# A change to a kernel

A Trainium2 kernel in Tile for eight cores. Each change is traced through the code before it is run; then its result is given, and at the end why.

## The inputs

From the reference program:

~~~python
D_MODEL = 1024
BATCH = 1
SEQ = 512
DEPTH = 2
GRID_W = 64
Q_BLOCK = 128
ROPE_THETA = 10000.0
EPS = 1e-6
N_HEADS_A = 8
N_KV_A = 2
GROUP_A = N_HEADS_A // N_KV_A
HEAD_DIM_A = 64
WIDTH_A = N_HEADS_A * HEAD_DIM_A
N_HEADS_B = 8
Q_LORA = 384
KV_LORA = 256
QK_NOPE = 64
QK_ROPE = 32
V_DIM_B = 64
WIDTH_B = N_HEADS_B * V_DIM_B
IN_SIZES = (WIDTH_A, N_KV_A * HEAD_DIM_A, N_KV_A * HEAD_DIM_A, Q_LORA, KV_LORA, QK_ROPE, D_MODEL, D_MODEL)
IN_COLS = sum(IN_SIZES)
N_MOD = 6
N_EXPERTS = 16
N_GROUPS = 4
EXPERTS_PER_GROUP = N_EXPERTS // N_GROUPS
TOP_K = 2
D_EXPERT = 512
MOE_BLOCK = 128
kernel_name = "hybrid_gqa_mla_grouped_moe_encoder"
_drawn_inputs = setup_float32
def setup_float32(seed: int = 0) -> dict:
    key = jax.random.key(0)
    ks = jax.random.split(key, 22)
    f32 = jnp.float32
    nrm = lambda k, shape, s: jax.random.normal(k, shape, f32) * s
    gain = lambda k, shape: 1.0 + 0.01 * jax.random.normal(k, shape, f32)
    return {
        "x": nrm(ks[0], (BATCH, SEQ, D_MODEL), 1.0),
        "c": nrm(ks[1], (BATCH, D_MODEL), 1.0),
        "w_ada": nrm(ks[2], (DEPTH, D_MODEL, N_MOD * D_MODEL), 0.5 * D_MODEL ** -0.5),
        "b_ada": nrm(ks[3], (DEPTH, N_MOD * D_MODEL), 0.01),
        "norm1": gain(ks[4], (DEPTH, D_MODEL)),
        "w_in": nrm(ks[5], (DEPTH, D_MODEL, IN_COLS), D_MODEL ** -0.5),
        "q_norm_a": gain(ks[6], (DEPTH, HEAD_DIM_A)),
        "k_norm_a": gain(ks[7], (DEPTH, HEAD_DIM_A)),
        "q_a_norm": gain(ks[8], (DEPTH, Q_LORA)),
        "kv_norm": gain(ks[9], (DEPTH, KV_LORA)),
        "w_q_b": nrm(ks[10], (DEPTH, Q_LORA, N_HEADS_B * (QK_NOPE + QK_ROPE)), Q_LORA ** -0.5),
        "w_kv_b": nrm(ks[11], (DEPTH, KV_LORA, N_HEADS_B * (QK_NOPE + V_DIM_B)), KV_LORA ** -0.5),
        "w_proj_a": nrm(ks[12], (DEPTH, WIDTH_A, D_MODEL), WIDTH_A ** -0.5),
        "w_proj_b": nrm(ks[13], (DEPTH, WIDTH_B, D_MODEL), WIDTH_B ** -0.5),
        "w_o": nrm(ks[14], (DEPTH, D_MODEL, D_MODEL), D_MODEL ** -0.5),
        "norm2": gain(ks[15], (DEPTH, D_MODEL)),
        "w_router": nrm(ks[16], (D_MODEL, N_EXPERTS), D_MODEL ** -0.5),
        "router_bias": nrm(ks[17], (N_EXPERTS,), 0.01),
        "w1": nrm(ks[18], (DEPTH, N_EXPERTS, D_MODEL, D_EXPERT), D_MODEL ** -0.5),
        "w3": nrm(ks[19], (DEPTH, N_EXPERTS, D_MODEL, D_EXPERT), D_MODEL ** -0.5),
        "w2": nrm(ks[20], (DEPTH, N_EXPERTS, D_EXPERT, D_MODEL), D_EXPERT ** -0.5),
        "norm_f": gain(ks[21], (D_MODEL,)),
    }
def setup_float32(seed=0):
    import zlib
    import numpy as np
    out = dict(_drawn_inputs(seed))
    spreads = {}
    factors = {'norm1': 5.885,
     'q_norm_a': 8.0,
     'k_norm_a': 8.0,
     'q_a_norm': 8.0,
     'kv_norm': 8.0,
     'norm_f': 5.486}
    for name, (base, spread) in spreads.items():
        noise = np.random.default_rng([zlib.crc32(name.encode()), seed]).standard_normal(out[name].shape)
        drawn = base * np.exp(spread * noise) if base else spread * noise
        out[name] = __import__('jax').numpy.asarray(drawn.astype(out[name].dtype))
    for name, factor in factors.items():
        out[name] = (out[name] * factor).astype(out[name].dtype)
    return out
def setup_inputs():
    return {k: jnp.asarray(v).astype(jnp.bfloat16) for k, v in setup_float32(0).items()}
~~~

## The kernel

This version passes the check below. Parts that the changes do not touch are left out, as marked.

~~~python
import numpy as np
import concourse.bass as bass
from concourse import mybir
BF, F16, F32, F32R = mybir.dt.bfloat16, mybir.dt.float16, mybir.dt.float32, mybir.dt.float32r
ALU, ACT, AX = mybir.AluOpType, mybir.ActivationFunctionType, mybir.AxisListType
G8 = [list(range(8))]
C8 = ("core_a", "core_b", "hbm")
EPS = 1e-6
def input_shard_spec():
    return {
        "x": (None, C8, None), "c": (None, C8), "w_ada": (None, C8, None),
        "w1": (None, C8, None, None), "w3": (None, C8, None, None), "w2": (None, C8, None, None),
    }
def rope_tables():
    row = np.repeat(np.arange(8, dtype=np.float32), 64)
    col = np.tile(np.arange(64, dtype=np.float32), 8)
    def cs(rot):
# ... lines 18 to 20 left out
        return np.cos(ang).T.astype(np.float32), np.sin(ang).T.astype(np.float32)
    ca, sa = cs(64)
    cb, sb = cs(32)
    ta = np.concatenate([ca, ca, -sa, sa], 0)
    tbr = np.concatenate([cb, cb, -sb, sb], 0)
    tb = np.concatenate([np.ones((64, 512), np.float32), tbr], 0) * np.float32(96.0 ** -0.5)
    tk = np.ascontiguousarray(tbr.reshape(64, 8, 64).transpose(1, 0, 2))
    return ta, tb.astype(np.float32), tk
def kernel(tc, ins, outs):
    nc = tc.nc
    out = outs[0]
    V, S, P, T, Y = nc.vector, nc.scalar, nc.gpsimd, nc.tensor, nc.sync
# ... lines 33 to 35 left out
        for j in range(2):
            sel_np[r, 2 * r + j, j, :] = 1.0
    d_ta = nc.inline_tensor(ta_np, name="ropea")
    d_tb = nc.inline_tensor(tb_np, name="ropeb")
    d_tk = nc.inline_tensor(tk_np, name="ropek")
    d_sel = nc.inline_tensor(sel_np, name="expsel")
    d_id = nc.inline_tensor(np.eye(128, dtype=np.float32), name="ident")
    pid = Y.partition_id()
    with tc.sbuf_pool(name="const", bufs=1) as cst, tc.sbuf_pool(name="wt", bufs=1) as wt, \
            tc.sbuf_pool(name="act", bufs=1) as act, tc.sbuf_pool(name="tmp", bufs=2) as tmp, \
# ... lines 46 to 132 stand in the diff
        V.tensor_copy(idh[:], id32[:])
        ones32 = cst.tile([128, 128], F32, name="ones32")
        V.memset(ones32[:], 1.0)
        ones = cst.tile([128, 128], F32R, name="ones")
        V.tensor_copy(ones[:], ones32[:])
        epsc = cst.tile([128, 1], F32, name="epsc")
# ... lines 139 to 147 stand in the diff
        rb32 = cst.tile([64, 16], F32, name="rb32")
        P.tensor_copy(rb32[:], rb[:])
        xT = act.tile([128, 8, 64], F32, name="xT")
        pt = bank((128, 8, 64), BF)
        for k in range(8):
            T.transpose(pt[:, k, :], xr[:, k * 128:(k + 1) * 128], idb[0:64, 0:64])
        V.tensor_copy(xT[:], pt[:])
        vec1 = cst.tile([128, 96], F32, name="vec1")
        pt = bank((128, 96), BF)
        T.transpose(pt[:], vr1[:], idb[0:96, 0:96])
        V.tensor_copy(vec1[:], pt[:])
        vec2 = cst.tile([128, 54], F32, name="vec2")
        pt = bank((128, 54), BF)
        T.transpose(pt[:], vr2[:], idb[0:54, 0:54])
        V.tensor_copy(vec2[:], pt[:])
        c32 = cst.tile([128, 1], F32, name="c32")
        V.tensor_copy(c32[:], crow[:])
        cth = cst.tile([128, 1], F32, name="cth")
        S.activation(cth[:], c32[:], ACT.Tanh, scale=0.5)
        cs = cst.tile([128, 1], F32, name="cs")
        V.scalar_tensor_tensor(cs[:], cth[:], 1.0, c32[:], ALU.add, ALU.mult)
        V.tensor_scalar(cs[:], cs[:], 0.5, None, ALU.mult)
        c2 = cst.tile([128, 2], F16, name="c2")
# ... lines 171 to 177 stand in the diff
                T.matmul(pm[:, j, :], wada[:, g // 48, (g % 48) * 128:(g % 48 + 1) * 128], c2[:], start=True, stop=True)
# ... lines 179 to 185 stand in the diff
        def mv(l, m):
            return mod[:, l * 48 + m * 8:l * 48 + m * 8 + 8]
        def norm_scale(nvec, sc, name):
            a = cst.tile([128, 8], F32, name=name)
            V.scalar_tensor_tensor(a[:], sc, 1.0, nvec, ALU.add, ALU.mult)
            return a
        def rstd_of(dst, src, inv_n):
            S.activation(dst, src, ACT.Ln, scale=inv_n, bias=epsc[:][0:dst.shape[0]])
            S.activation(dst, dst, ACT.Exp, scale=-0.5)
        def newton(r, v, inv_n, tag):
            t = tmp.tile([128, r.free_size()], F32, name="nw" + tag, tag=tag, bufs=5 if tag == "f2k" else 1)[0:r.shape[0]]
            if len(r.shape) == 3:
                t = t.rearrange("p (a b) -> p a b", a=r.shape[1])
            V.tensor_tensor(t, r, r, ALU.mult)
            V.tensor_tensor(t, t, v, ALU.mult)
# ... lines 201 to 206 stand in the diff
            for k in range(8):
# ... lines 208 to 214 stand in the diff
                    V.tensor_scalar(h[:, k, :], h[:, k, :], A[:, k:k + 1], None, ALU.mult)
# ... lines 216 to 223 stand in the diff
            h = layer_norm(A1, mv(l, 0))
            hl = act.tile([128, 2, 8, 64], F16, name="hl")
            V.tensor_copy(hl[:, 0], h[:])
# ... lines 227 to 233 stand in the diff
                for k in range(8):
                    for i in range(nt):
                        T.matmul(pl[0:m, s, :], w["lat"][:, k, s * 128:s * 128 + m], hl[:, i, k, :],
                                 start=(k == 0 and i == 0), stop=(k == 7 and i == nt - 1))
            FS, on = (F32, ones32) if two else (F32R, ones)
            sql = tmp.tile([128, 5, 64], F32, name="sql", bufs=1)[:].bitcast(FS)
            S.activation(sql, pl[:, 0:5, :], ACT.Square)
            latg = tmp.tile([128, 5, 64], F32, name="latg", bufs=1)
            for s in range(5):
                col = 44 + l * 3 + s if s < 3 else 50 + l * 2 + s - 3
                V.tensor_scalar(latg[:, s, :], pl[:, s, :], vec2[:, col:col + 1], None, ALU.mult)
            krp = tmp.tile([64, 64], F32, name="krp")
            V.tensor_tensor(krp[:], pl[0:64, 5, :], tkb[:], ALU.mult)
            pst = bank((128, 2, 64))
            for s in range(3):
                T.matmul(pst[:, 0, :], on[:], sql[:, s, :], start=(s == 0), stop=(s == 2))
            for s in range(2):
                T.matmul(pst[:, 1, :], on[:], sql[:, 3 + s, :], start=(s == 0), stop=(s == 1))
            rl = tmp.tile([128, 2, 64], F32, name="rl")
            S.activation(rl[:, 0, :], pst[:, 0, :], ACT.Ln, scale=1.0 / 384, bias=epsc[:])
            S.activation(rl[:, 1, :], pst[:, 1, :], ACT.Ln, scale=1.0 / 256, bias=epsc[:])
            S.activation(rl[:], rl[:], ACT.Exp, scale=-0.5)
            if two:
                newton(rl[:, 0], pst[:, 0], 1.0 / 384, "nwl")
                newton(rl[:, 1], pst[:, 1], 1.0 / 256, "nwl")
            V.tensor_tensor(latg[:, 0:3], latg[:, 0:3], rl[:, 0:1, :].to_broadcast([128, 3, 64]), ALU.mult)
            V.tensor_tensor(latg[:, 3:5], latg[:, 3:5], rl[:, 1:2, :].to_broadcast([128, 2, 64]), ALU.mult)
            ls = act.tile([128, 2, 6, 64], F16, name="ls")[:, 0:nt]
            P.memset(ls[0:64, :, 5, :], 0.0)
            kr = tmp.tile([32, 64], F32, name="kr")
            V.tensor_tensor(kr[:], krp[0:32], krp[32:64], ALU.add)
            V.tensor_copy(ls[:, 0, 0:5], latg[:])
            for q in (64, 96):
                V.tensor_copy(ls[q:q + 32, 0, 5, :], kr[:])
            if two:
                V.tensor_tensor(ls[:, 1, 0:5], latg[:], ls[:, 0, 0:5], ALU.subtract)
                krh = tmp.tile([32, 64], F16, name="krh")
                V.tensor_copy(krh[:], kr[:])
# ... lines 272 to 278 stand in the diff
                    for k in range(8):
                        T.matmul(b[:], wt_[:, k, :] if cols is None else wt_[:, k, cols, :], hT[i][:, k, :],
                                 start=(i == 0 and k == 0), stop=(i == nt - 1 and k == 7))
                return b
            def split(dst_hi, dst_lo, src):
# ... lines 284 to 326 stand in the diff
                for j in range(nt):
# ... lines 328 to 372 stand in the diff
                for k in range(3):
                    T.matmul(pqb[:], w["qb"][:, k, :], latT[:, i, k, :], start=(n == 0), stop=(n == 3 * nt - 1))
                    n += 1
            qb32 = tmp.tile([128, 512], F32, name="prk", tag="f2k", bufs=5)
            V.tensor_tensor(qb32[:], pqb[:], tb[:], ALU.mult)
            qb = [act.tile([128, 512], F16, name=f"qb{i}") for i in range(nt)]
            split(qb[0][:], qb[1][:] if two else None, qb32[:])
            pkb = bank((64, 512))
            n = 0
            for i in range(nt):
                for k in range(2):
                    T.matmul(pkb[:], w["kvb"][:, k, 0:64], latT[:, i, 3 + k, :], start=(n == 0), stop=(n == 2 * nt - 1))
                    n += 1
            kb = [act.tile([128, 512], F16, name=f"kb{i}") for i in range(nt)]
            split(kb[0][0:64], kb[1][0:64] if two else None, pkb[:])
            for i in range(nt):
                P.tensor_copy(kb[i][64:128], latT[64:128, i, 5, :])
            pvb = bank((128, 4, 64))
            for i in range(4):
                n = 0
                for j in range(nt):
                    for k in range(2):
# ... lines 395 to 419 stand in the diff
                for r in range(8):
                    for i in range(nt):
                        st = dict(start=(n == 0), stop=(n == 8 * nt - 1))
                        T.matmul(ya[:, m, :], w["p"][0:64, r, m * 128:(m + 1) * 128], orc[0:64, r, i, :], **st)
                        T.matmul(yb[:, m, :], w["p"][64:128, r, m * 128:(m + 1) * 128], orc[64:128, r, i, :], **st)
                        n += 1
            u = tmp.tile([128, 8, 64], F32, name="mu", tag="f2k", bufs=5)
            v = tmp.tile([128, 8, 64], F32, name="mvv", tag="f2k", bufs=5)
            V.scalar_tensor_tensor(u[:], gr[:, :, 0, :], 1.0, ya[:], ALU.add, ALU.mult)
            V.scalar_tensor_tensor(v[:], gr[:, :, 1, :], 1.0, yb[:], ALU.add, ALU.mult)
            V.tensor_tensor(u[:], u[:], v[:], ALU.add)
            mh = [act.tile([128, 8, 64], F16, name=f"mh{i}") for i in range(nt)]
            split(mh[0][:], mh[1][:] if two else None, u[:])
            g1 = cst.tile([128, 8], F32, name=f"g1_{l}")
            V.tensor_scalar(g1[:], mv(l, 2), 0.5, None, ALU.mult)
            po = bank((128, 8, 64))
            for m in range(8):
                n = 0
                for k in range(8):
                    for i in range(nt):
                        T.matmul(po[:, m, :], w["o"][:, k, m * 128:(m + 1) * 128], mh[i][:, k, :], start=(n == 0), stop=(n == 8 * nt - 1))
# ... lines 441 to 453 stand in the diff
            sm = lambda shape, nm: tmp.tile([64] + list(shape), F32, name="r_" + nm)
            sc = sm([16], "sc")
            S.activation(sc[:], pr[:], ACT.Tanh, scale=0.5)
            V.tensor_scalar(sc[:], sc[:], 0.5, 0.5, ALU.mult, ALU.add)
            bi = sm([4, 4], "bi")
            V.tensor_tensor(bi[:].rearrange("p g e -> p (g e)"), sc[:], rb32[:], ALU.add)
            hi, lo = sm([4, 2], "hi"), sm([4, 2], "lo")
            V.tensor_tensor(hi[:], bi[:, :, 0:2], bi[:, :, 2:4], ALU.max)
            V.tensor_tensor(lo[:], bi[:, :, 0:2], bi[:, :, 2:4], ALU.min)
            t1, s2, l2 = sm([4], "t1"), sm([4], "s2"), sm([4], "l2")
# ... lines 464 to 467 left out
            V.tensor_tensor(t1[:], t1[:], s2[:], ALU.add)
            gm = sm([1], "gm")
            V.tensor_reduce(gm[:], t1[:], AX.X, ALU.max)
            pen = sm([4], "pen")
            V.tensor_scalar(pen[:], t1[:], gm[:], 1.0, ALU.is_ge, ALU.subtract)
            V.tensor_scalar(pen[:], pen[:], 1e9, None, ALU.mult)
            mk = sm([4, 4], "mk")
            V.tensor_tensor(mk[:], bi[:], pen[:][:, :, None].to_broadcast([64, 4, 4]), ALU.add)
# ... lines 476 to 479 left out
            V.scalar_tensor_tensor(gt[:], mk2, t8[:, 1:2], sc[:], ALU.is_ge, ALU.mult)
            gsum = sm([1], "gsum")
            V.tensor_reduce(gsum[:], gt[:], AX.X, ALU.add)
            V.reciprocal(gsum[:], gsum[:])
            V.tensor_scalar(gt[:], gt[:], gsum[:], 0.5, ALU.mult, ALU.mult)
            pg = bank((16, 64))
            T.transpose(pg[:], gt[:], id32[0:64, 0:64])
# ... lines 487 to 489 left out
            exch([(gT[:].rearrange("e (r t) -> e r t", t=64), gl[:], dict(repeat="R e t -> S e R t"))])
            ac = act.tile([128, 8, 512], F16, name="hT1")
            for e in range(2):
                w1, w3, _ = ew[e]
                pge = bank()
                T.matmul(pge[:], sel[:, e, :], gT[:], start=True, stop=True)
                gb = tmp.tile([128, 512], F32, name="gb", tag="f2k", bufs=5)
                S.activation(gb[:], pge[:], ACT.Copy)
                for m in range(4):
                    h1, h3 = bank(), bank()
                    for ww, hh in ((w1, h1), (w3, h3)):
                        for k in range(8):
                            T.matmul(hh[:], ww[:, k, m * 128:(m + 1) * 128], hT[:, k, :], start=(k == 0), stop=(k == 7))
                    th = tmp.tile([128, 512], F32, name="th", tag="f2k", bufs=5)
                    S.activation(th[:], h1[:], ACT.Tanh, scale=0.5)
                    V.scalar_tensor_tensor(th[:], th[:], 1.0, h1[:], ALU.add, ALU.mult)
                    V.tensor_tensor(th[:], th[:], gb[:], ALU.mult)
                    V.tensor_tensor(ac[:, e * 4 + m, :], th[:], h3[:], ALU.mult)
            ys = act.tile([128, 2, 6, 512], F16, name="latT")[:].rearrange("p i s t -> p (i s) t")[:, 0:8]
            for m in range(8):
                py = bank()
                for e in range(2):
                    for k in range(4):
                        T.matmul(py[:], ew[e][2][:, k, m * 128:(m + 1) * 128], ac[:, e * 4 + k, :], start=(e == 0 and k == 0), stop=(e == 1 and k == 3))
                if m % 2:
                    S.activation(ys[:, m, :], py[:], ACT.Copy)
# ... lines 516 to 536 stand in the diff
        tm = act.tile([64, 8, 128], BF, name="tm")
        pt = bank((64, 8, 128), BF)
        for k in range(8):
            T.transpose(pt[:, k, :], hb[:, k, :], idb[:])
        V.tensor_copy(tm[:], pt[:])
        og = wt.tile([128, 8, 1024], BF, name="wp")[0:64]
        exch([(og[:], tm[:].rearrange("p a b -> p (a b)"), dict(repeat="R p c -> S p R c"))])
        Y.dma_start(out=out[0].rearrange("(r t) d -> t r d", t=64), in_=og[:])
~~~

## The check

Each version is built for the chip and then run in the instruction-level simulator with its race detector on. The run must end, and the outputs must be finite and agree with the reference within bounds. A version can fail by a data race, a semaphore race, a deadlock, NaN or inf, wrong values, a read of memory that it has not written, or a refusal by the build. The simulator fills memory that was never written with NaN and refuses most reads of bytes that still belong to an earlier tile. Tile gives a tile its slot at its first write; tiles of one tag take their slots in the order in which the code first writes them, while other ready work may be reordered; a deadlock over slots is found when the kernel is built. The race detector takes semaphore waits and drains, with what follows from them, as order. Queue order serves between TensorE's matmuls and transposes, except in the row-tile case below; on another engine it does not order a compute instruction's write after an earlier compute instruction's read, whatever the distance. It also counts as data races, when nothing orders them, two engines on one PSUM bank and 32-partition quadrant, reads included; two matmuls from different row tiles of one tiling mode into one bank and quadrant; and two Pool instructions in which different Q7 cores both read or both write the same 16 partitions, the cores being counted from each operand's start partition. A wait on an engine's compute instruction covers its earlier compute instructions. Most reads of SBUF or PSUM bytes last written under another tensor's name are refused, padding included.

## Change 1, to the kernel above

~~~diff
--- before.py
+++ after.py
@@ -46,87 +46,97 @@
             tc.psum_pool(name="ps", bufs=8) as ps:
         def bank(shape=(128, 512), dt=F32):
             return ps.tile(list(shape), dt, name="bank", tag="bank")
-        def exch(pairs):
+        marks = {}
+        def exch(pairs, mark=None):
             with tc.collective(replica_groups=G8, shared_outs=[o for o, _, _ in pairs], sems=len(pairs)) as cc:
+                waits = []
                 for (o, i, kw), sem in zip(pairs, cc.sems):
-                    inc = cc.remote_dma_broadcast_einops(o, i, remote_sem=sem, **kw)
+                    waits.append((sem, cc.remote_dma_broadcast_einops(o, i, remote_sem=sem, **kw), o))
+                if mark:
+                    marks[mark] = cc.last_trigger
+                for sem, inc, o in waits:
                     cc.wait_inc(sem, inc, acquire=[o])
-        S.preload_act_table_set("natural_log_exp_and_others")
+        def load(dst, src, after=None, eng=None):
+            i = (eng or Y).dma_start(out=dst, in_=src)
+            if after:
+                tc.add_manual_dep(i.ins, marks[after].ins.name,
+                                  mybir.DependencyInfo(mybir.DependencyClass.Sync, mybir.DependencyReason.DATA))
+        LNEXP, EXPTANH = "natural_log_exp_and_others", "exp_and_others"
+        S.preload_act_table_set(EXPTANH)
         xr = cst.tile([64, 1024], BF, name="xr")
         Y.dma_start(out=xr[:], in_=ins["x"][0])
         crow = cst.tile([128, 1], BF, name="crow")
-        Y.dma_start(out=crow[:], in_=ins["c"].rearrange("o p -> p o"))
+        S.dma_start(out=crow[:], in_=ins["c"].rearrange("o p -> p o"))
         wada = wt.tile([128, 12288], BF, name="ex", bufs=2)[:].rearrange("p (l c) -> p l c", l=2)
         Y.dma_start(out=wada[:, 0, 0:2048], in_=ins["w_ada"][0, :, 0:2048])
         id32 = cst.tile([128, 128], F32, name="id32")
-        Y.dma_start(out=id32[:], in_=d_id[:, :])
+        S.dma_start(out=id32[:], in_=d_id[:, :])
         vr1 = cst.tile([96, 128], BF, name="vr1")
-        Y.dma_start(out=vr1[:], in_=ins["b_ada"].rearrange("l (m p) -> (l m) p", p=128))
+        S.dma_start(out=vr1[:], in_=ins["b_ada"].rearrange("l (m p) -> (l m) p", p=128))
         vr2 = cst.tile([54, 128], BF, name="vr2")
-        Y.dma_start(out=vr2[0:16], in_=ins["norm1"].rearrange("l (m p) -> (l m) p", p=128))
-        Y.dma_start(out=vr2[16:32], in_=ins["norm2"].rearrange("l (m p) -> (l m) p", p=128))
-        Y.dma_start(out=vr2[32:40], in_=ins["norm_f"].rearrange("(m p) -> m p", p=128))
+        S.dma_start(out=vr2[0:16], in_=ins["norm1"].rearrange("l (m p) -> (l m) p", p=128))
+        S.dma_start(out=vr2[16:32], in_=ins["norm2"].rearrange("l (m p) -> (l m) p", p=128))
+        S.dma_start(out=vr2[32:40], in_=ins["norm_f"].rearrange("(m p) -> m p", p=128))
         for j, nm in ((40, "q_norm_a"), (42, "k_norm_a")):
-            Y.dma_start(out=vr2[j:j + 2, 0:64], in_=ins[nm][:, :])
-            Y.dma_start(out=vr2[j:j + 2, 64:96], in_=ins[nm][:, 32:64])
-            Y.dma_start(out=vr2[j:j + 2, 96:128], in_=ins[nm][:, 0:32])
-        Y.dma_start(out=vr2[44:50], in_=ins["q_a_norm"].rearrange("l (m p) -> (l m) p", p=128))
-        Y.dma_start(out=vr2[50:54], in_=ins["kv_norm"].rearrange("l (m p) -> (l m) p", p=128))
+            S.dma_start(out=vr2[j:j + 2, 0:64], in_=ins[nm][:, :])
+            S.dma_start(out=vr2[j:j + 2, 64:96], in_=ins[nm][:, 32:64])
+            S.dma_start(out=vr2[j:j + 2, 96:128], in_=ins[nm][:, 0:32])
+        S.dma_start(out=vr2[44:50], in_=ins["q_a_norm"].rearrange("l (m p) -> (l m) p", p=128))
+        S.dma_start(out=vr2[50:54], in_=ins["kv_norm"].rearrange("l (m p) -> (l m) p", p=128))
         tkb = cst.tile([64, 64], F32, name="tkb")
         Y.dma_start(out=tkb[:], in_=d_tk[bass.ds(pid, 1)].rearrange("o p t -> p (o t)"))
         ta = cst.tile([128, 512], F32, name="ta")
-        Y.dma_start(out=ta[:], in_=d_ta[:, :])
         tb = cst.tile([128, 512], F32, name="tb")
-        Y.dma_start(out=tb[:], in_=d_tb[:, :])
         sel = cst.tile([16, 2, 128], F32, name="sel")
-        Y.dma_start(out=sel[:], in_=d_sel[bass.ds(pid, 1)].rearrange("o e j m -> e (o j) m"))
         wr = cst.tile([128, 8, 16], BF, name="wr")
-        Y.dma_start(out=wr[:], in_=ins["w_router"].rearrange("(k p) e -> p k e", p=128))
+        S.dma_start(out=wr[:], in_=ins["w_router"].rearrange("(k p) e -> p k e", p=128))
         rb = cst.tile([64, 16], BF, name="rb")
-        Y.dma_start(out=rb[:], in_=ins["router_bias"][None, :].to_broadcast([64, 16]))
-        def mixer_weights(l):
-            w = {}
+        S.dma_start(out=rb[:], in_=ins["router_bias"][None, :].to_broadcast([64, 16]))
+        def mixer_weights(l, part, after=None):
+            w = W[l]
             wi = ins["w_in"][l].rearrange("(k p) c -> p k c", p=128)
-            wl = w["lat"] = wt.tile([128, 8, 704], BF, name="wlat")
-            Y.dma_start(out=wl[:, :, 0:672], in_=wi[:, :, 768:1440])
-            P.tensor_copy(wl[:, :, 672:688], wl[:, :, 656:672])
-            P.tensor_copy(wl[:, :, 688:704], wl[:, :, 640:656])
-            wq = w["q"] = wt.tile([128, 8, 128], BF, name="wq")
-            Y.dma_start(out=wq[:, :, 0:64], in_=wi[:, :, bass.ds(pid * 64, 64)])
-            wk = w["k"] = wt.tile([128, 8, 128], BF, name="wk")
-            Y.dma_start(out=wk[:, :, 0:64], in_=wi[:, :, bass.ds((pid // 4) * 64 + 512, 64)])
-            for a in (wq, wk):
-                P.tensor_copy(a[:, :, 64:96], a[:, :, 32:64])
-                P.tensor_copy(a[:, :, 96:128], a[:, :, 0:32])
-            wv = w["v"] = wt.tile([128, 8, 64], BF, name="wv")
-            Y.dma_start(out=wv[:], in_=wi[:, :, bass.ds((pid // 4) * 64 + 640, 64)])
-            wg = w["g"] = wt.tile([128, 8, 2, 128], BF, name="wg")
-            Y.dma_start(out=wg[:, :, 0, :], in_=wi[:, :, bass.ds(pid * 128 + 1440, 128)])
-            Y.dma_start(out=wg[:, :, 1, :], in_=wi[:, :, bass.ds(pid * 128 + 2464, 128)])
-            wqb = w["qb"] = wt.tile([128, 3, 128], BF, name="wqb")
-            Y.dma_start(out=wqb[:, :, 0:96], in_=ins["w_q_b"][l].rearrange("(k p) c -> p k c", p=128)[:, :, bass.ds(pid * 96, 96)])
-            P.tensor_copy(wqb[:, :, 96:112], wqb[:, :, 80:96])
-            P.tensor_copy(wqb[:, :, 112:128], wqb[:, :, 64:80])
-            wkv = w["kvb"] = wt.tile([128, 2, 128], BF, name="wkv")
-            Y.dma_start(out=wkv[:], in_=ins["w_kv_b"][l].rearrange("(k p) c -> p k c", p=128)[:, :, bass.ds(pid * 128, 128)])
-            wp = w["p"] = wt.tile([128, 8, 1024], BF, name="wp")
-            Y.dma_start(out=wp[0:64], in_=ins["w_proj_a"][l].rearrange("(r p) c -> p r c", p=64))
-            Y.dma_start(out=wp[64:128], in_=ins["w_proj_b"][l].rearrange("(r p) c -> p r c", p=64))
-            wo = w["o"] = wt.tile([128, 8, 1024], BF, name="wo")
-            Y.dma_start(out=wo[:], in_=ins["w_o"][l].rearrange("(k p) c -> p k c", p=128))
-            return w
-        def expert_weights(l, e):
-            t = wt.tile([128, 12288], BF, name="ex", bufs=2)
-            a = t[:, 0:4096].rearrange("p (k c) -> p k c", k=8)
-            b = t[:, 4096:8192].rearrange("p (k c) -> p k c", k=8)
-            c = t[:, 8192:12288].rearrange("p (k c) -> p k c", k=4)
-            Y.dma_start(out=a, in_=ins["w1"][l, e].rearrange("(k p) c -> p k c", p=128))
-            Y.dma_start(out=b, in_=ins["w3"][l, e].rearrange("(k p) c -> p k c", p=128))
-            Y.dma_start(out=c, in_=ins["w2"][l, e].rearrange("(k p) c -> p k c", p=128))
-            return a, b, c
-        W0 = mixer_weights(0)
-        Y.dma_start(out=wada[:, 0, 2048:6144], in_=ins["w_ada"][0, :, 2048:6144])
-        Y.dma_start(out=wada[:, 1, :], in_=ins["w_ada"][1])
+            if part == 0:
+                wk = w["k"] = wt.tile([128, 8, 128], BF, name="wk")
+                load(wk[:, :, 0:64], wi[:, :, bass.ds((pid // 4) * 64 + 512, 64)], after)
+                wq = w["q"] = wt.tile([128, 8, 128], BF, name="wq")
+                load(wq[:, :, 0:64], wi[:, :, bass.ds(pid * 64, 64)], after)
+                wv = w["v"] = wt.tile([128, 8, 64], BF, name="wv")
+                load(wv[:], wi[:, :, bass.ds((pid // 4) * 64 + 640, 64)], after)
+                for a in (wk, wq):
+                    P.tensor_copy(a[:, :, 64:96], a[:, :, 32:64])
+                    P.tensor_copy(a[:, :, 96:128], a[:, :, 0:32])
+            if part == 1:
+                wl = w["lat"] = wt.tile([128, 8, 704], BF, name="wlat")
+                load(wl[:, :, 0:672], wi[:, :, 768:1440], after)
+                P.tensor_copy(wl[:, :, 672:688], wl[:, :, 656:672])
+                P.tensor_copy(wl[:, :, 688:704], wl[:, :, 640:656])
+            if part == 2:
+                wg = w["g"] = wt.tile([128, 8, 2, 128], BF, name="wg")
+                load(wg[:, :, 0, :], wi[:, :, bass.ds(pid * 128 + 1440, 128)], after)
+                wqb = w["qb"] = wt.tile([128, 3, 128], BF, name="wqb")
+                load(wqb[:, :, 0:96], ins["w_q_b"][l].rearrange("(k p) c -> p k c", p=128)[:, :, bass.ds(pid * 96, 96)], after)
+                wkv = w["kvb"] = wt.tile([128, 2, 128], BF, name="wkv")
+                load(wkv[:], ins["w_kv_b"][l].rearrange("(k p) c -> p k c", p=128)[:, :, bass.ds(pid * 128, 128)], after)
+                load(wg[:, :, 1, :], wi[:, :, bass.ds(pid * 128 + 2464, 128)], after)
+                P.tensor_copy(wqb[:, :, 96:112], wqb[:, :, 80:96])
+                P.tensor_copy(wqb[:, :, 112:128], wqb[:, :, 64:80])
+            if part == 3:
+                wp = w["p"] = wt.tile([128, 8, 1024], BF, name="wp")
+                load(wp[0:64], ins["w_proj_a"][l].rearrange("(r p) c -> p r c", p=64), after)
+                load(wp[64:128], ins["w_proj_b"][l].rearrange("(r p) c -> p r c", p=64), after)
+            if part == 4:
+                wo = w["o"] = wt.tile([128, 8, 1024], BF, name="wo")
+                for h in range(2):
+                    load(wo[:, 4 * h:4 * h + 4], ins["w_o"][l].rearrange("(k p) c -> p k c", p=128)[:, 4 * h:4 * h + 4], after)
+        def expert_weights(l, e, part, after=None):
+            if part == 0:
+                t = wt.tile([128, 12288], BF, name="ex", bufs=2)
+                EW[l][e] = (t[:, 0:4096].rearrange("p (k c) -> p k c", k=8), t[:, 4096:8192].rearrange("p (k c) -> p k c", k=8),
+                            t[:, 8192:12288].rearrange("p (k c) -> p k c", k=4))
+            load(EW[l][e][part], ins[("w1", "w3", "w2")[part]][l, e].rearrange("(k p) c -> p k c", p=128), after)
+        W, EW = [{}, {}], [{}, {}]
+        mixer_weights(0, 0)
+        load(ta[:], d_ta[:, :])
         idb = cst.tile([128, 128], BF, name="idb")
         V.tensor_copy(idb[:], id32[:])
         idh = cst.tile([128, 128], F16, name="idh")
@@ -139,9 +149,9 @@
         V.memset(epsc[:], EPS)
         vca = cst.tile([128, 4, 2, 128], F16, name="vca")
         vcb = cst.tile([128, 4, 2, 128], F16, name="vcb")
-        P.memset(vca[:, :, 0, 64:128], 1.0)
+        P.memset(vca[:, :, 0, 64:128], 0.0)
         P.memset(vca[:, :, 1, 64:128], 0.0)
-        P.memset(vcb[:, :, 0, 0:64], 1.0)
+        P.memset(vcb[:, :, 0, 0:64], 0.0)
         P.memset(vcb[:, :, 1, 0:64], 0.0)
         wr32 = cst.tile([128, 8, 16], F32, name="wr32")
         P.tensor_copy(wr32[:], wr[:])
@@ -171,7 +181,7 @@
         V.tensor_copy(c2[:, 0:1], cs[:])
         V.tensor_tensor(c2[:, 1:2], cs[:], c2[:, 0:1], ALU.subtract)
         mod = cst.tile([128, 96], F32, name="mod")
-        def mod_piece(l0, j0, n):
+        def mod_piece(l0, j0, n, mark=None):
             pm = bank((128, n, 2))
             for j in range(n):
                 g = l0 * 48 + j0 + j
@@ -179,7 +189,7 @@
             mp = cst.tile([128, n], F32, name=f"mp{l0}_{j0}")
             V.tensor_reduce(mp[:], pm[:], AX.X, ALU.add)
             mr = cst.tile([128, 8, n], F32, name=f"mr{l0}_{j0}")
-            exch([(mr[:], mp[:], dict(repeat="R p c -> S p R c"))])
+            exch([(mr[:], mp[:], dict(repeat="R p c -> S p R c"))], mark)
             g = l0 * 48 + j0
             V.tensor_reduce(mod[:, g:g + n], mr[:].rearrange("p r c -> p c r"), AX.X, ALU.add)
             V.tensor_tensor(mod[:, g:g + n], mod[:, g:g + n], vec1[:, g:g + n], ALU.add)
@@ -201,6 +211,7 @@
             V.tensor_scalar(t, t, -0.5 * inv_n, 1.5, ALU.mult, ALU.add)
             V.tensor_tensor(r, r, t, ALU.mult)
         def layer_norm(A, B):
+            S.preload_act_table_set(LNEXP)
             sq = tmp.tile([128, 8, 64], F32R, name="sq", bufs=1)
             S.activation(sq[:], xT[:], ACT.Square)
             pb = bank((128, 64))
@@ -208,7 +219,7 @@
                 T.matmul(pb[:], ones[:], sq[:, k, :], start=(k == 0), stop=(k == 7))
             rs = tmp.tile([128, 64], F32, name="rs")
             rstd_of(rs[:], pb[:], 1.0 / 1024)
-            h = tmp.tile([128, 8, 64], F32, name="hn")
+            h = tmp.tile([128, 8, 64], F32, name="hn", bufs=1)
             V.tensor_tensor(h[:], xT[:], rs[:][:, None, :].to_broadcast([128, 8, 64]), ALU.mult)
             for k in range(8):
                 if B is None:
@@ -216,8 +227,9 @@
                 else:
                     V.tensor_scalar(h[:, k, :], h[:, k, :], A[:, k:k + 1], B[:, k:k + 1], ALU.mult, ALU.add)
             return h
-        mod_piece(0, 0, 16)
-        def mixer(l, w):
+        mod_piece(0, 0, 16, "mod")
+        mixer_weights(0, 1, "mod")
+        def mixer(l, w, hook):
             two = l == 0
             nt = 2 if two else 1
             A1 = norm_scale(vec2[:, l * 8:l * 8 + 8], mv(l, 1), f"A1_{l}")
@@ -227,7 +239,8 @@
             if two:
                 V.tensor_tensor(hl[:, 1], h[:], hl[:, 0], ALU.subtract)
             hT = [act.tile([128, 8, 512], F16, name=f"hT{i}") for i in range(nt)]
-            exch([(hT[i][:].rearrange("p k (r t) -> p k r t", t=64), hl[:, i], dict(repeat="R p k t -> S p k R t")) for i in range(nt)])
+            exch([(hT[i][:].rearrange("p k (r t) -> p k r t", t=64), hl[:, i], dict(repeat="R p k t -> S p k R t")) for i in range(nt)], f"h{l}")
+            hook("h")
             pl = bank((128, 6, 64))
             for s in range(6):
                 m = 128 if s < 5 else 64
@@ -272,7 +285,8 @@
                 for q in (64, 96):
                     V.tensor_tensor(ls[q:q + 32, 1, 5, :], kr[:], krh[:], ALU.subtract)
             latT = act.tile([128, 2, 6, 512], F16, name="latT")[:, 0:nt]
-            exch([(latT[:].rearrange("p i s (r t) -> p i s r t", t=64), ls[:], dict(repeat="R p i s t -> S p i s R t"))])
+            exch([(latT[:].rearrange("p i s (r t) -> p i s r t", t=64), ls[:], dict(repeat="R p i s t -> S p i s R t"))], f"lat{l}")
+            hook("lat")
             def proj(wt_, cols=None):
                 b = bank()
                 for i in range(nt):
@@ -284,43 +298,44 @@
                 V.tensor_copy(dst_hi, src)
                 if two:
                     V.tensor_tensor(dst_lo, src, dst_hi, ALU.subtract)
+            def colbcast(cols, pairs):
+                b = bank()
+                for i in range(4):
+                    wv_ = tmp.tile([128, 128], F32, name="wcol")
+                    for (p0, p1, c) in pairs:
+                        V.tensor_scalar(wv_[:, p0:p1], ones32[:, p0:p1], cols[:, i, c:c + 1], None, ALU.mult)
+                    T.matmul(b[:, i * 128:(i + 1) * 128], wv_[:], id32[:], start=True, stop=True)
+                return b
+            def head_rstd(sq, name):
+                pst_ = bank((128, 4, 2))
+                for i in range(4):
+                    T.matmul(pst_[:, i, :], sq[:, i * 128:(i + 1) * 128], on[:, 0:2], start=True, stop=True)
+                r = tmp.tile([128, 4, 1], F32, name=name)
+                rstd_of(r[:], pst_[:, :, 0:1], 1.0 / 128)
+                if two:
+                    newton(r[:, :, 0], pst_[:, :, 0], 1.0 / 128, "nwq")
+                return r
             pk = proj(w["k"])
             sqk = tmp.tile([128, 512], F32, name="sqk", tag="f2k", bufs=5)[:].bitcast(FS)
             S.activation(sqk, pk[:], ACT.Square)
             prk = tmp.tile([128, 512], F32, name="prk", tag="f2k", bufs=5)
             V.scalar_tensor_tensor(prk[:], pk[:], vec2[:, 42 + l:43 + l], ta[:], ALU.mult, ALU.mult)
-            pks = bank()
-            T.matmul(pks[:], on[:], sqk, start=True, stop=True)
-            rk = tmp.tile([64, 512], F32, name="rk", tag="f2k", bufs=5)
-            rstd_of(rk[:], pks[0:64], 1.0 / 128)
-            if two:
-                newton(rk[:], pks[0:64], 1.0 / 128, "f2k")
+            pq = proj(w["q"])
+            rkc = head_rstd(sqk, "rkc")
             ks = tmp.tile([64, 512], F32, name="ks", tag="f2k", bufs=5)
             V.tensor_tensor(ks[:], prk[0:64], prk[64:128], ALU.add)
-            V.tensor_tensor(ks[:], ks[:], rk[:], ALU.mult)
+            sqq = tmp.tile([128, 512], F32, name="sqk", tag="f2k", bufs=5)[:].bitcast(FS)
+            S.activation(sqq, pq[:], ACT.Square)
+            prq = tmp.tile([128, 512], F32, name="prk", tag="f2k", bufs=5)
+            V.scalar_tensor_tensor(prq[:], pq[:], vec2[:, 40 + l:41 + l], ta[:], ALU.mult, ALU.mult)
+            rkb = colbcast(rkc, [(0, 64, 0)])
+            V.tensor_tensor(ks[:], ks[:], rkb[0:64], ALU.mult)
             kah = act.tile([128, 512], F16, name="kah")
             kal = act.tile([128, 512], F16, name="kal") if two else None
             split(kah[0:64], kal[0:64] if two else None, ks[:])
             if two:
                 P.tensor_copy(kah[64:128], kah[0:64])
                 P.tensor_copy(kal[64:128], kal[0:64])
-            pq = proj(w["q"])
-            sqq = tmp.tile([128, 512], F32, name="sqk", tag="f2k", bufs=5)[:].bitcast(FS)
-            S.activation(sqq, pq[:], ACT.Square)
-            prq = tmp.tile([128, 512], F32, name="prk", tag="f2k", bufs=5)
-            V.scalar_tensor_tensor(prq[:], pq[:], vec2[:, 40 + l:41 + l], ta[:], ALU.mult, ALU.mult)
-            pqs = bank((128, 4, 2))
-            for i in range(4):
-                T.matmul(pqs[:, i, :], sqq[:, i * 128:(i + 1) * 128], on[:, 0:2], start=True, stop=True)
-            rq = tmp.tile([128, 4], F32, name="rq")
-            rstd_of(rq[:], pqs[:, :, 0], 1.0 / 128)
-            if two:
-                newton(rq[:], pqs[:, :, 0], 1.0 / 128, "nwq")
-            V.tensor_scalar(rq[:], rq[:], 0.125, None, ALU.mult)
-            qs = tmp.tile([64, 512], F32, name="ks", tag="f2k", bufs=5)
-            V.tensor_tensor(qs[:], prq[0:64], prq[64:128], ALU.add)
-            qa = act.tile([128, 512], F16, name="qa")
-            split(qa[0:64], qa[64:128], qs[:])
             pv = bank((128, 4, 64))
             for i in range(4):
                 n = 0
@@ -328,45 +343,18 @@
                     for k in range(8):
                         T.matmul(pv[:, i, :], hT[j][:, k, i * 128:(i + 1) * 128], w["v"][:, k, :], start=(n == 0), stop=(n == 8 * nt - 1))
                         n += 1
+            rqc = head_rstd(sqq, "rqc")
+            rq = tmp.tile([128, 4], F32, name="rq")
+            V.tensor_scalar(rq[:], rqc[:, :, 0], 0.125, None, ALU.mult)
+            qs = tmp.tile([64, 512], F32, name="ks", tag="f2k", bufs=5)
+            V.tensor_tensor(qs[:], prq[0:64], prq[64:128], ALU.add)
+            qa = act.tile([128, 512], F16, name="qa")
+            split(qa[0:64], qa[64:128], qs[:])
             split(vca[:, :, 0, 0:64], vca[:, :, 1, 0:64], pv[:])
-            osd = act.tile([128, 2, 512], F16, name="osd")[:, 0:nt]
-            def attention(hh, score, scale_bias, vc):
-                O = bank()
-                for i in range(4):
-                    s = bank()
-                    score(s, i)
-                    nb, sc = scale_bias(s, i)
-                    p = tmp.tile([128, 512], F16, name="pexp")
-                    S.activation(p[:], s[:], ACT.Exp, bias=nb, scale=sc)
-                    pt = bank((128, 4, 128), F16)
-                    for j in range(4):
-                        T.transpose(pt[:, j, :], p[:, j * 128:(j + 1) * 128], idh[:])
-                    pT = tmp.tile([128, 4, 128], F16, name="pT")
-                    V.tensor_copy(pT[:], pt[:])
-                    n = 0
-                    for j in range(4):
-                        for t in range(nt):
-                            T.matmul(O[:, i * 128:(i + 1) * 128], vc[:, j, t, :], pT[:, j, :], start=(n == 0), stop=(n == 4 * nt - 1))
-                            n += 1
-                o0, s0 = (0, 64) if hh == 0 else (64, 0)
-                ri = tmp.tile([128, 512], F32, name="ri", tag="f2k", bufs=5)
-                S.activation(ri[o0:o0 + 64], O[s0:s0 + 64], ACT.Ln)
-                S.activation(ri[o0:o0 + 64], ri[o0:o0 + 64], ACT.Exp, scale=-1.0)
-                V.tensor_tensor(ri[o0:o0 + 64], O[o0:o0 + 64], ri[o0:o0 + 64], ALU.mult)
-                split(osd[o0:o0 + 64, 0, :], osd[o0:o0 + 64, 1, :] if two else None, ri[o0:o0 + 64])
-            def score_a(s, i):
-                if two:
-                    T.matmul(s[:], qa[:, i * 128:(i + 1) * 128], kah[:], start=True, stop=False)
-                    T.matmul(s[:], qa[:, i * 128:(i + 1) * 128], kal[:], start=False, stop=True)
-                else:
-                    T.matmul(s[:], qa[0:64, i * 128:(i + 1) * 128], kah[0:64], start=True, stop=True)
-            def sb_a(s, i):
-                m = tmp.tile([128, 1], F32, name="mx")
-                V.tensor_reduce(m[:], s[:], AX.X, ALU.max)
-                nb = tmp.tile([128, 1], F32, name="nb")
-                V.scalar_tensor_tensor(nb[:], m[:], -1.0, rq[:, i:i + 1], ALU.mult, ALU.mult)
-                return nb[:], rq[:, i:i + 1]
-            attention(0, score_a, sb_a, vca)
+            gsr = act.tile([128, 8, 8, 64], F16, name="gsr")[:].rearrange("p a b t -> p (a b t)").bitcast(F32)
+            gs = gsr[:, 0:1024].rearrange("p (c t) -> p c t", c=2)
+            gr = gsr[:, 1024:2048].rearrange("p (r c t) -> p r c t", r=8, c=2)
+            pg0 = proj(w["g"], 0)
             pqb = bank()
             n = 0
             for i in range(nt):
@@ -395,25 +383,71 @@
                         T.matmul(pvb[:, i, :], latT[:, j, 3 + k, i * 128:(i + 1) * 128], w["kvb"][:, k, 64:128], start=(n == 0), stop=(n == 2 * nt - 1))
                         n += 1
             split(vcb[:, :, 0, 64:128], vcb[:, :, 1, 64:128], pvb[:])
-            def score_b(s, i):
+            pg1 = proj(w["g"], 1)
+            S.preload_act_table_set(EXPTANH)
+            for c, b in enumerate((pg0, pg1)):
+                S.activation(gs[:, c, :], b[:], ACT.Tanh, scale=0.5)
+            exch([(gr, gs, dict(rearrange="R p c (S t) -> S p R c t"))])
+            osd = act.tile([128, 2, 512], F16, name="osd")[:, 0:nt]
+            sums = tmp.tile([128, 4, 2], F32, name="sums")
+            st_, pp, pts = {}, {}, {}
+            O = []
+            def unit_s(u):
+                hh, i = u // 4, u % 4
                 q = slice(i * 128, (i + 1) * 128)
-                pr = [(0, 0), (1, 0), (0, 1)] if two else [(0, 0)]
-                for n, (a, b) in enumerate(pr):
-                    T.matmul(s[:], qb[a][:, q], kb[b][:], start=(n == 0), stop=(n == len(pr) - 1))
-            def sb_b(s, i):
-                m = tmp.tile([128, 1], F32, name="mx")
-                V.tensor_reduce(m[:], s[:], AX.X, ALU.max, negate=True)
-                return m[:], 1.0
-            attention(1, score_b, sb_b, vcb)
-            gsr = act.tile([128, 8, 8, 64], F16, name="gsr")[:].rearrange("p a b t -> p (a b t)").bitcast(F32)
-            gs = gsr[:, 0:1024].rearrange("p (c t) -> p c t", c=2)
-            for c in range(2):
-                b = proj(w["g"], c)
-                S.activation(gs[:, c, :], b[:], ACT.Tanh, scale=0.5)
-            gr = gsr[:, 1024:2048].rearrange("p (r c t) -> p r c t", r=8, c=2)
-            exch([(gr[:], gs[:], dict(rearrange="R p c (S t) -> S p R c t"))])
+                b = st_[u] = bank()
+                if hh == 0 and two:
+                    ops = [(qa[:, q], kah[:]), (qa[:, q], kal[:])]
+                elif hh == 0:
+                    ops = [(qa[0:64, q], kah[0:64])]
+                else:
+                    ops = [(qb[a][:, q], kb[c][:]) for a, c in ([(0, 0), (1, 0), (0, 1)] if two else [(0, 0)])]
+                for n, (a, c) in enumerate(ops):
+                    T.matmul(b[:], a, c, start=(n == 0), stop=(n == len(ops) - 1))
+                m = tmp.tile([128, 1], F32, name="mx", bufs=4)
+                V.tensor_reduce(m[:], b[:], AX.X, ALU.max, negate=True)
+                sc = 1.0
+                if hh == 0:
+                    sc = rq[:, i:i + 1]
+                    m2 = tmp.tile([128, 1], F32, name="nb", bufs=4)
+                    V.tensor_tensor(m2[:], m[:], sc, ALU.mult)
+                    m = m2
+                p = pp[u] = tmp.tile([128, 512], F16, name="pexp", bufs=3)
+                S.activation(p[:], b[:], ACT.Exp, bias=m[:], scale=sc, accum_out=sums[:, i, hh:hh + 1])
+            def unit_t(u):
+                pt = bank((128, 4, 128), F16)
+                for j in range(4):
+                    T.transpose(pt[:, j, :], pp[u][:, j * 128:(j + 1) * 128], idh[:])
+                t = pts[u] = tmp.tile([128, 4, 128], F16, name="pT")
+                V.tensor_copy(t[:], pt[:])
+            def unit_v(u):
+                hh, i = u // 4, u % 4
+                if u == 0:
+                    O.append(bank())
+                vc = (vca, vcb)[hh]
+                n = 0
+                for j in range(4):
+                    for t in range(nt):
+                        T.matmul(O[0][:, i * 128:(i + 1) * 128], vc[:, j, t, :], pts[u][:, j, :],
+                                 start=(hh == 0 and n == 0), stop=(hh == 1 and n == 4 * nt - 1), skip_group_check=True)
+                        n += 1
+            for u in range(10):
+                if u < 8:
+                    unit_s(u)
+                if 1 <= u < 9:
+                    unit_t(u - 1)
+                if u >= 2:
+                    unit_v(u - 2)
+            rs_ = tmp.tile([128, 4, 2], F32, name="rsum")
+            V.reciprocal(rs_[:], sums[:])
+            rb_ = colbcast(rs_, [(0, 64, 0), (64, 128, 1)])
+            rbs = tmp.tile([128, 512], F32, name="ri", tag="f2k", bufs=5)
+            S.activation(rbs[:], rb_[:], ACT.Copy)
+            V.tensor_tensor(rbs[:], O[0][:], rbs[:], ALU.mult)
+            split(osd[:, 0, :], osd[:, 1, :] if two else None, rbs[:])
             orc = act.tile([128, 8, 2, 64], F16, name="orc")[:, :, 0:nt]
-            exch([(orc[:], osd[:], dict(rearrange="R p i (S t) -> S p R i t"))])
+            exch([(orc[:], osd[:], dict(rearrange="R p i (S t) -> S p R i t"))], f"o{l}")
+            hook("o")
             ya, yb = bank((128, 8, 64)), bank((128, 8, 64))
             for m in range(8):
                 n = 0
@@ -441,13 +475,15 @@
                         n += 1
             for m in range(8):
                 V.scalar_tensor_tensor(xT[:, m, :], po[:, m, :], g1[:, m:m + 1], xT[:, m, :], ALU.mult, ALU.add)
-        def moe(l, ew):
+        def moe(l, ew, hook):
             A2 = norm_scale(vec2[:, 16 + l * 8:24 + l * 8], mv(l, 4), f"A2_{l}")
             h = layer_norm(A2, mv(l, 3))
             hl = act.tile([128, 2, 8, 64], F16, name="hl")
             V.tensor_copy(hl[:, 0], h[:])
             hT = act.tile([128, 8, 512], F16, name="hT0")
-            exch([(hT[:].rearrange("p k (r t) -> p k r t", t=64), hl[:, 0], dict(repeat="R p k t -> S p k R t"))])
+            exch([(hT[:].rearrange("p k (r t) -> p k r t", t=64), hl[:, 0], dict(repeat="R p k t -> S p k R t"))], f"h2{l}")
+            hook("h2")
+            S.preload_act_table_set(EXPTANH)
             pr = bank((64, 16))
             for k in range(8):
                 T.matmul(pr[:], h[:, k, :], wr32[:, k, :], start=(k == 0), stop=(k == 7))
@@ -516,21 +552,53 @@
                 else:
                     V.tensor_copy(ys[:, m, :], py[:])
             yr = act.tile([128, 8, 8, 64], F16, name="gsr")
-            exch([(yr[:], ys[:], dict(rearrange="R p k (S t) -> S p R k t"))])
+            exch([(yr[:], ys[:], dict(rearrange="R p k (S t) -> S p R k t"))], f"y{l}")
+            hook("y")
             pz = bank((128, 8, 64))
             for r in range(8):
                 T.matmul(pz[:], idh[:], yr[:, r], start=(r == 0), stop=(r == 7))
             g2 = mv(l, 5)
             for m in range(8):
                 V.scalar_tensor_tensor(xT[:, m, :], pz[:, m, :], g2[:, m:m + 1], xT[:, m, :], ALU.mult, ALU.add)
-        E0 = [expert_weights(0, e) for e in range(2)]
-        mod_piece(0, 16, 80)
-        mixer(0, W0)
-        W1 = mixer_weights(1)
-        moe(0, E0)
-        E1 = [expert_weights(1, e) for e in range(2)]
-        mixer(1, W1)
-        moe(1, E1)
+        def hooks(l, after):
+            tag = after + str(l)
+            def do(n):
+                if l == 0 and n == "h":
+                    load(tb[:], d_tb[:, :], tag)
+                    mixer_weights(0, 2, tag)
+                if l == 0 and n == "lat":
+                    load(wada[:, 0, 2048:6144], ins["w_ada"][0, :, 2048:6144], tag)
+                    load(wada[:, 1, 0:3072], ins["w_ada"][1, :, 0:3072], tag)
+                    load(wada[:, 1, 3072:6144], ins["w_ada"][1, :, 3072:6144], tag)
+                    mixer_weights(0, 3, tag)
+                    mixer_weights(0, 4, tag)
+                    load(sel[:], d_sel[bass.ds(pid, 1)].rearrange("o e j m -> e (o j) m"), tag)
+                    expert_weights(0, 0, 0, tag)
+                if l == 0 and n == "o":
+                    expert_weights(0, 0, 1, tag)
+                    expert_weights(0, 0, 2, tag)
+                    mod_piece(0, 16, 80)
+                if l == 0 and n == "h2":
+                    for p in range(3):
+                        expert_weights(0, 1, p, tag)
+                    for p in range(4):
+                        mixer_weights(1, p, tag)
+                if l == 0 and n == "y":
+                    pass
+                if l == 1 and n == "h":
+                    mixer_weights(1, 4, tag)
+                if l == 1 and n == "lat":
+                    for e in range(2):
+                        for p in range(2):
+                            expert_weights(1, e, p, tag)
+                if l == 1 and n == "o":
+                    for e in range(2):
+                        expert_weights(1, e, 2, tag)
+            do(after)
+        mixer(0, W[0], lambda n: hooks(0, n))
+        moe(0, EW[0], lambda n: hooks(0, n))
+        mixer(1, W[1], lambda n: hooks(1, n))
+        moe(1, EW[1], lambda n: hooks(1, n))
         hf = layer_norm(vec2[:, 32:40], None)
         hb = act.tile([128, 8, 64], BF, name="hb")
         V.tensor_copy(hb[:], hf[:])
~~~

### Trace

1. The diff, hunk by hunk:
- `exch`: all broadcasts are issued first, the trigger is kept in `marks`, and the waits follow; one semaphore per pair.
- `load`: a DMA with an optional manual Sync edge on a mark.
- Small loads move from `Y` to `S`; loads of `ta`, `tb`, `sel` move later.
- `mixer_weights` and `expert_weights` are split into parts; tags `wk`, `wq`, `wlat`, `wp`, `wo`, `ex` (two slots).
- `vca`, `vcb`: fills of 1.0 become 0.0.
- `mod_piece` takes a mark; `layer_norm` preloads `LNEXP`, and `hn` drops to one buffer.
- New `colbcast` (tag `wcol`, two slots, one bank) and `head_rstd` (one bank, `rkc`/`rqc`).
- The k and q paths are interleaved, and the gate exchange moves before attention.
- Attention becomes a pipeline `unit_s`/`unit_t`/`unit_v` over one bank `O[0]`, with row sums in `sums` and `skip_group_check=True`.
- `hooks` place the loads and `mod_piece(0, 16, 80)`.

2. `exch`: could a wait meet another pair's increment? Each tuple carries its own `sem`, and `for sem, inc, o in waits: cc.wait_inc(sem, inc, acquire=[o])` pairs it with its own count and output. For `hT0`/`hT1` there are two semaphores and two waits. No count is shared.

3. Loads. The `ex` tag order is `wada`, expert (0,0), expert (0,1), expert (1,0), expert (1,1). Slot 1 holds `wada`, slot 2 expert (0,0), first written in the "lat" hook. Expert (0,1) needs `wada` released; its last reader is `mod_piece(0, 16, 80)` in the "o" hook, before "h2". Columns 2048:6144 of layer 0 and 0:6144 of layer 1 are loaded in "lat", so all 80 groups have data. Expert (1,0) is first written in layer 1's "lat", after `moe(0, ...)`. No cycle appears.

4. First reads of moved data. `tb` is loaded in "h" and first read at `V.tensor_tensor(qb32[:], pqb[:], tb[:], ALU.mult)`, later in the code. `ta` is loaded before `mixer`. `sel` is loaded in "lat" and read in `moe`. `wg`, `wqb`, `wkv` arrive in "h", `wp` and `wo` in "lat". `mod` columns 0:16 serve `A1` and `mv(0, 0)`; `mv(0, 2)` is read after the "o" hook. Every moved read has an earlier writer under the same name.

5. Activation tables. `Tanh` of `cth` runs under `EXPTANH`; `layer_norm` to `head_rstd` need Ln and Exp under `LNEXP`; then `S.preload_act_table_set(EXPTANH)` precedes gate Tanh and attention Exp. The Trainium skill's page "ScalarE: Activation LUTs" lists exp and tanh together in `exp_and_others`, and copy as filler in every set. The removed attention Ln is replaced by `V.reciprocal`, so no Ln runs there.

6. `head_rstd`: `T.matmul(pst_[:, i, :], sq[:, i * 128:(i + 1) * 128], on[:, 0:2], ...)` writes two columns for i = 0 to 3, each a complete one-matmul group. `r` is [128, 4, 1] and `rstd_of` gets `pst_[:, :, 0:1]`; shapes agree. `newton` receives [128, 4] against [128, 4]. All of `r` is written.

7. `colbcast`, first call: `rkb = colbcast(rkc, [(0, 64, 0)])`, layer 0. For i = 0, `wv_ = tmp.tile([128, 128], F32, name="wcol")` takes slot 0 at its first write. The inner loop has one trip: p0 = 0, p1 = 64, so `V.tensor_scalar(wv_[:, p0:p1], ...)` writes columns 0 to 63, bytes 0 to 255 of 512 in each partition. Then `T.matmul(b[:, i * 128:(i + 1) * 128], wv_[:], id32[:], start=True, stop=True)` reads all 128 columns as the stationary operand.

8. Does anything else write columns 64:128 of that tile? The name `wcol` occurs only here, there is no memset, and this is the first call of `colbcast` in the program. i = 1 takes slot 1 with the same half-write; i = 2 and i = 3 return to slots 0 and 1 and write 0:64 again. So bytes 256 to 511 were never written under this name when the first matmul reads them. Only the later call `colbcast(rs_, [(0, 64, 0), (64, 128, 1)])` fills both halves, after four such reads.

9. Would the bad columns be harmless because `V.tensor_tensor(ks[:], ks[:], rkb[0:64], ALU.mult)` takes only partitions 0 to 63? Output partition m comes from stationary column m, so the unwritten columns land in partitions 64 to 127 of the bank, which nobody reads. The values therefore do not spread, but the read by the TensorE instruction still covers unwritten bytes, whether NaN-filled or left by another tile. That is a fault of the read itself.

10. Remaining place: the accumulation in `O[0]`. `unit_v` runs u = 0 to 7; flags are `start=(hh == 0 and n == 0)`. u = 0 starts at columns 0:128, u = 1 at 128:256, u = 2 at 256:384, u = 3 at 384:512, all in one bank and all four quadrants. The Trainium skill's page "PSUM — Partial Sum Buffer" states that a starting matmul clears the written bits of the whole 2 KiB bank on the quadrants it writes. After u = 3 only columns 384:512 have bits set.

11. u = 4 (hh = 1, i = 0) issues its first matmul without start onto columns 0:128, whose bits are clear, so it overwrites. `vcb[:, :, :, 0:64]` is now 0, so partitions 0:64 of columns 0:128 become 0 and head A's sum is lost. The same happens for u = 5 and u = 6; u = 7 accumulates properly. In three quarters of the query columns branch A vanishes, giving finite wrong values in both layers. `skip_group_check=True` names away the check on groups, so that check need not stop it.

12. Banks in the pipeline: `O[0]` holds one bank for the whole loop; at most a few score and transpose banks are live beside it, and `pg0` is released by the gate Tanh before. Eight buffers suffice. `pexp` has three slots for a lag of one unit and `pT` two. `sums` is written in every (i, hh) by `accum_out` before `V.reciprocal`.

13. Space: `hn` gives back 2 KiB per partition, `pexp` adds 1 KiB and `wcol` 1 KiB, with small columns besides; the total cannot be formed from the printed lines, and growth is small.

14. Weighing. Two faults stand. The half-written `wcol` tile is read by the first `colbcast` matmul in layer 0's k path, on every schedule. The lost head A sums arise later, in layer 0's attention, and would show only in the comparison. The unwritten read is met first, so the forecast is a failure on reading memory that was never written, with wrong values behind it.

Verdict before the run: it reads memory that it has not written, or goes out of bounds (chance of passing: 3 in 100).

### Result

The version read memory that it had not written, or went out of bounds.

~~~text
concourse.bass_interp.WorkerFailure: Worker process crashed during simulation: 1 (exit code 1), 2 (exit code 1), 3 (exit code 1), 4 (exit code 1), 5 (exit code 1), 6 (exit code 1), 7 (exit code 1), 8 (exit code 1)
Worker 1 raised RuntimeError: Attempt to read data for sbuf tensor wcol_499 (id: 71) accessed memory that's partially uninitialized
(The other workers' errors are in this exception's `raised`, and on stderr.)
~~~

## Trying a fix

Steps 7 and 8 found it: the message's `wcol_499` is a `wv_` tile of `colbcast(rkc, [(0, 64, 0)])`, partially uninitialized in columns 64:128. The call must fill all 128 columns. Step 11's separate fault, the repeated start in bank `O[0]`, is mended with it.

~~~diff
--- before.py
+++ after.py
@@ -329,5 +329,5 @@
             prq = tmp.tile([128, 512], F32, name="prk", tag="f2k", bufs=5)
             V.scalar_tensor_tensor(prq[:], pq[:], vec2[:, 40 + l:41 + l], ta[:], ALU.mult, ALU.mult)
-            rkb = colbcast(rkc, [(0, 64, 0)])
+            rkb = colbcast(rkc, [(0, 128, 0)])
             V.tensor_tensor(ks[:], ks[:], rkb[0:64], ALU.mult)
             kah = act.tile([128, 512], F16, name="kah")
@@ -430,5 +430,5 @@
                     for t in range(nt):
                         T.matmul(O[0][:, i * 128:(i + 1) * 128], vc[:, j, t, :], pts[u][:, j, :],
-                                 start=(hh == 0 and n == 0), stop=(hh == 1 and n == 4 * nt - 1), skip_group_check=True)
+                                 start=(u == 0 and n == 0), stop=(hh == 1 and n == 4 * nt - 1), skip_group_check=True)
                         n += 1
             for u in range(10):
~~~

Both `colbcast` calls now write columns 0 to 127 before the matmul reads them, with no new tile. One start in `O[0]` clears the bank's bits once: units 1 to 3 overwrite fresh columns and units 4 to 7 add. This needs unit 0's start to stay first in TensorE's queue. Space is unchanged. The untested exchanges, manual edges and `accum_out` sums remain the main risk. Chance of passing: 62 in 100.

The patched version passed the check.

The run confirms that the two edits together pass; the patched version was not run on a chip. The first edit cures the unwritten read: the whole operand now has a writer. No run tested the `start` edit alone, so its need is not proven. Nothing of the change is given up, except that the first call fills 64 more columns, whose output nobody reads. Narrowing the operand to the filled columns in the first call should also serve, since only `rkb[0:64]` is read.

## Why change 1 failed

The rule that decides it is the check's refusal of unwritten bytes, shown in the message. Before the change no such tile existed: the k path took its sums from a matmul with the fully written `on[:]`.

For this fault alone only the checker objects. A matmul computes `lhsT.T @ rhs`, so unwritten stationary columns reach only output partitions 64 to 127, and `rkb[0:64]` is all that is read. The first edit therefore satisfies the check without changing any value that is used.

The trace in hindsight. Steps 7 and 8 decided it, and step 9 rightly kept the damage out of the values.

The second fault, in steps 10 and 11, was never run by itself, since the first message came before attention. The PSUM page supports it: each starting matmul clears the whole bank's written bits on the quadrants it writes, so u = 4, 5 and 6 would overwrite head A, with the zero columns of `vcb` on its partitions. Before the change each column group was finished before the next start, and each head had its own bank. The patched version keeps one bank with one start, at u = 0: units 1 to 3 then overwrite where the bits are clear, and units 4 to 7 add. Step 12 counted banks loosely, and step 13 formed no total; the patched version, with the same tiles, builds and passes.

To carry over. When a helper fills a scratch tile through a list of column ranges and a matmul then reads the whole tile, add up the ranges for every call and compare them with the operand read, even where the extra output partitions are never used.
